# A change to a kernel

A Trainium2 kernel in raw Bass. Each change is traced through the code before it is run; then its result is given, and at the end why.

## The inputs

From the reference program:

~~~python
D_MODEL = 1024
BATCH = 1
SEQ = 1024
DEPTH = 1
DEC_BATCH = 8
DEC_SEQ = 4
PAST_LEN = 4096
PAGE_SIZE = 128
C_CONV = D_MODEL
CONV_WIDTH = 31
N_HEADS = 8
QK_NOPE = 128
QK_ROPE = 64
V_DIM = 128
Q_LORA = 384
KV_LORA = 256
ROPE_THETA = 10000.0
Q_BLOCK = 128
ATTN_SCALE = (QK_NOPE + QK_ROPE) ** -0.5
D_FF = 2816
FFN_CONV_WIDTH = 3
DN_ALPHA = (2.0 * DEPTH) ** 0.25
DN_BETA = (8.0 * DEPTH) ** -0.25
LN_EPS = 1e-5
RMS_EPS = 1e-6
SPLIT_Q = 2 * C_CONV
SPLIT_KV = SPLIT_Q + Q_LORA
SPLIT_KR = SPLIT_KV + KV_LORA
SPLIT_GATE = SPLIT_KR + QK_ROPE
IN_WIDTH = SPLIT_GATE + 2 * D_MODEL
POOL_NUM, POOL_DEN = 5, 4
kernel_name = 'hybrid_conformer_mla_convffn_deepnorm_step'
~~~

The reference program's inputs, by name, type and shape:

~~~text
x_prompt: float32 [1, 1024, 1024]
x_sample: float32 [8, 4, 1024]
cache_kv_latent: float32 [1, 320, 128, 256]
cache_k_rope: float32 [1, 320, 128, 64]
state_conv: float32 [1, 8, 30, 1024]
state_ffn_conv: float32 [1, 8, 2, 5632]
page_table: int32 [8, 32]
w_in: float32 [1, 1024, 4800]
b_in: float32 [1, 4800]
conv_dw_w: float32 [1, 31, 1024]
conv_dw_b: float32 [1, 1024]
conv_ln_g: float32 [1, 1024]
conv_ln_b: float32 [1, 1024]
w_conv_out: float32 [1, 1024, 1024]
q_norm_g: float32 [1, 384]
w_uq: float32 [1, 384, 1536]
kv_norm_g: float32 [1, 256]
w_uk: float32 [1, 256, 8, 128]
w_uv: float32 [1, 256, 8, 128]
w_mla_out: float32 [1, 1024, 1024]
w_mix_out: float32 [1, 1024, 1024]
ln1_g: float32 [1, 1024]
ln1_b: float32 [1, 1024]
w_up: float32 [1, 1024, 5632]
ffn_dw_w: float32 [1, 3, 5632]
ffn_dw_b: float32 [1, 5632]
w_down: float32 [1, 2816, 1024]
ln2_g: float32 [1, 1024]
ln2_b: float32 [1, 1024]
~~~

## The kernel

This version passes the check below. Parts that the changes do not touch are left out, as marked.

~~~python
from contextlib import ExitStack
import numpy as np
import concourse.bass as bass
from concourse import mybir
F32 = mybir.dt.float32
F32R = mybir.dt.float32r
BF16 = mybir.dt.bfloat16
I32 = mybir.dt.int32
ALU = mybir.AluOpType
ACT = mybir.ActivationFunctionType
AX = mybir.AxisListType
P = 128
D = 1024
S = 1024
NB, NT = 8, 4
NS = NB * NT
T = S + NS
CW = 31
FW = 3
H = 8
DN, DR, DV = 128, 64, 128
QL, KL = 384, 256
PAST, PAGE = 4096, 128
# ... lines 24 to 32 left out
NEG = -1.0e30
MT = D // P
CH = T // 3
KT = D // P
FT = F // P
HALO = CW - 1
KEEP = HALO + NS
V_A, V_GL, V_Q, V_KV, V_KR = 0, 8, 16, 19, 21
V_GA, V_GB, V_CB, V_LG, V_LB, V_QG, V_KG, V_FB = 22, 30, 38, 46, 54, 62, 65, 67
# ... lines 42 to 44 left out
def program(nc, A, O):
    ctx = ExitStack()
    with ctx:
        base0 = (nc.sbuf_base + 63) // 64 * 64
        top = nc.sbuf_usable_end
        def at(name, shape, dt, off):
            size = int(np.prod(shape[1:])) * (2 if dt == BF16 else 4)
            assert base0 + off + size <= top, (name, base0 + off + size, top)
            return nc.alloc_sbuf_tensor_at(name, shape, dt, offset=base0 + off)
        def sem(name):
            return ctx.enter_context(nc.semaphore(name))
        ident = at("ident", [P, P], F32, 0)
        maskc = at("maskc", [P, P], F32, 512)
        ones = at("ones", [P, P], F32, 1024)
# ... lines 59 to 64 left out
        RAW, HL = 2, 4
        R0 = 4480
        wraw = at("wraw", [P, RAW, D], F32, R0)
# ... lines 68 to 73 stand in the diff
        u = at("u", [P, MT, T], F32, R1 + 2 * XB)
        sl = at("sl", [P, MT, T], F32R, R1 + 2 * XB)
        sh = at("sh", [P, MT, T], F32R, R1 + 3 * XB)
        Y = R1 + 3 * XB
# ... lines 78 to 84 left out
        Z = R1 + 4 * XB
# ... lines 86 to 95 left out
        psx = [ctx.enter_context(nc.psum_tensor(f"ps{n}", [P, 3, 512], F32)) for n in "ab"]
        pst = ctx.enter_context(nc.psum_tensor("pst", [P, 2, 512], F32))
# ... lines 98 to 116 left out
        rk = at("rk", [P, T], F32, X0 + 63360)
# ... lines 118 to 120 left out
        U0 = X0 + 2 * XB
# ... lines 122 to 130 left out
        knh = at("knh", [P, S], F32R, U0 + 50176)
        knl = at("knl", [P, S], F32R, U0 + 54272)
        vh = at("vh", [P, 8, P], F32R, U0 + 58368)
        vl = at("vl", [P, 8, P], F32R, U0 + 62464)
        pbuf = [at(f"pbuf{j}", [P, S], F32, Z + 16896 + j * 4096) for j in range(2)]
# ... lines 136 to 170 stand in the diff
        mgl = at("mgl", [P, MT, T], F32R, X0 + 3 * XB)
        mt = (stat, s1)
        res = at("res", [P, MT, T], F32, X0)
        frows = at("frows", [NB * (FW - 1), 2 * F], F32, X0 + XB)
        pfx = at("pfx", [P, 2 * FT, NB, FW - 1], F32, Z + 25344)
# ... lines 176 to 250 left out
        pv_done = sem("pv_done")
        o_read = sem("pv_read")
        smp_in = sem("sample_tables_in")
        idx_done = sem("page_rows_known")
# ... lines 255 to 280 stand in the diff
        vl_done = sem("v_lo_done")
        gm_in = [sem(f"gate_b_and_merged_a_in{j}") for j in range(2)]
# ... lines 283 to 314 left out
        y_b = sem("ln2_bias_done")
        y_out = [sem(f"y_out{j}") for j in range(4)]
# ... lines 317 to 328 stand in the diff
            ring[name] = (j, uses[j])
            uses[j] += 1
        U1A = list(uses)
        uses = [uses[0] + 2 * MT, uses[1] + 2 * MT]
        for k, name in enumerate(("kv0", "kv1", "mean", "kr", "q0", "var", "q1", "q2", "ya0", "ya1",
# ... lines 334 to 367 left out
        w_in_v = A["w_in"].rearrange("l (k p) c -> p (l k) c", p=P)
        w_co_v = A["w_conv_out"].rearrange("l (k p) c -> p (l k) c", p=P)
        def slot3(t, n):
            return t[:, n % t.shape[1], :].rearrange("p (k c) -> p k c", c=P)
        def split(x):
# ... lines 373 to 378 stand in the diff
            for t in range(4):
                sp.dma_start(xrow[t][:, :], A["x_prompt"][0, t * P:(t + 1) * P, :]).then_inc(x_in[t], 16)
                if t == 0:
                    sp.dma_start(ident[:, :], A["c_ident"]).then_inc(c_in, 16)
            for t in range(4, 9):
                sp.wait_ge(x_hi, t - 3)
                if t < 8:
                    sp.dma_start(xrow[t % 4][:, :], A["x_prompt"][0, t * P:(t + 1) * P, :]).then_inc(x_in[t % 4], 16)
                else:
                    sp.dma_start(xrow[0][0:NS, :], A["x_sample"].rearrange("b t c -> (b t) c")).then_inc(x_in[0], 16)
            sp.dma_start(maskc[:, :], A["c_mask"]).then_inc(c2_in, 16)
            def load(n, src):
                sp.wait_ge(lo_done, n + 1)
                sp.dma_start(slot3(wraw, n % RAW), src).then_inc(raw_in[n % RAW], 16)
# ... lines 393 to 437 left out
            with sp.Fori(0, H) as h:
                sp.wait_ge(lo_done, 2 * h + (N2 + 1))
                s0, s1_ = slot3(wraw, N2), slot3(wraw, N2 + 1)
                sp.dma_start(s0[:, 0:3, :], uq[:, :, bass.ds(h * HQ, DN)]).then_inc(raw_in[0], 16)
                for c, w, f in kr_parts:
                    sp.dma_start(s0[:, 3:6, c:c + w], uq[:, :, bass.ds(h * HQ + (DN + f), w)]).then_inc(hq_in, 16)
                sp.dma_start(s0[:, 6:8, :], uk[:, :, bass.ds(h * DN, DN)]).then_inc(hq_in, 16)
                sp.wait_ge(lo_done, 2 * h + (N2 + 2))
                sp.dma_start(s1_[:, 0:2, :], uv[:, :, bass.ds(h * DV, DV)]).then_inc(raw_in[1], 16)
# ... lines 447 to 449 left out
            def w_next(n):
# ... lines 451 to 454 left out
                else:
                    c = ((n - N5) // 2) * P + ((n - N5) % 2) * F
                    load(n, w_up_v[:, :, c:c + P])
            def merge_in(m):
                sp.dma_start(tmp[m % 2][:, :], gb_d[m]).then_inc(gm_in[m % 2], 16)
# ... lines 460 to 466 stand in the diff
                sp.wait_ge(stg_out[j], 16 * (MT + 4))
            merge_in(0)
            merge_in(1)
            for m in range(MT):
                w_next(N3 + m + 2)
# ... lines 472 to 476 left out
            sp.dma_start(frows[:, :], A["state_ffn_conv"][0].rearrange("b t c -> (b t) c")).then_inc(fr_in, 16)
# ... lines 478 to 483 left out
            def ffn_load(g, kind):
                n, ns = blk(g, kind)
                sp.wait_ge(lo_done, n + 1)
                if kind in (DOWN0, DOWN1):
                    cols = slice(0, D // 2) if kind == DOWN0 else slice(D // 2, D)
                    rows_ = slice(FT - 2, FT) if g == "last" else bass.ds(g[0] * 4 + 2 * g[1], 2)
                    dst = wraw[:, ns % RAW, :].rearrange("p (k c) -> p k c", k=2)
# ... lines 491 to 508 left out
            for t in range(9):
                n = P if t < 8 else NS
                sp.wait_ge(y_b, t + 1)
                dst = O["y_p"][0, t * P:(t + 1) * P, :] if t < 8 else O["y_s"].rearrange("b t c -> (b t) c")
# ... lines 513 to 522 left out
        def _(act):
# ... lines 524 to 551 left out
            with act.Fori(0, MT // 2) as i:
                for s in range(2):
                    m = 2 * i + s
                    for t in range(4):
# ... lines 556 to 559 left out
                        if t == 0:
# ... lines 561 to 566 left out
                            nc.scalar.activation(split(g_ext[s][:, HALO:]), acc(0), ACT.Identity,
                                                 bias=vec[:, bass.ds(m + V_A, 1)]).then_inc(free[0], 1)
                        elif t == 1:
                            act.wait_ge(w_used, 4 * m + (HL + 2))
                            nc.scalar.activation(split(sg[s][:, :]), acc(1), ACT.Sigmoid,
                                                 bias=vec[:, bass.ds(m + V_GL, 1)]).then_inc(free[1], 1)
# ... lines 573 to 720 left out
            def act_head(h, s, more):
                for i in range(10):
                    if i < 8:
# ... lines 724 to 726 left out
                        src = psx[i % 2][:, :, :].rearrange("p b n -> p (b n)")[:, 0:n]
                        nc.scalar.activation(pbuf[i % 2][:, 0:n], src, ACT.Exp, bias=nmx[:, i:i + 1],
                                             accum_out=rs[:, i:i + 1]).then_inc(free[i % 2], 1)
# ... lines 730 to 741 left out
                    if i >= 3 and i % 2 == 1:
                        a_ = (i - 3) // 2
                        act.wait_ge(pv_done, 4 * h + (a_ + 2))
                        nc.scalar.activation(vt[:, bass.ds(h, 1), a_ * 2 * P:(a_ + 1) * 2 * P].rearrange("p o n -> p (o n)"),
                                             psx[a_ % 2][:, 2, 0:2 * P], ACT.Copy).then_inc(o_read, 1)
# ... lines 747 to 751 left out
            act.sem_inc(o_read, 2)
            act_project(0, 0)
            act_values(0, 0)
            with act.Fori(0, H // 2 - 1) as i:
                for s in range(2):
                    act_head(2 * i + s, s, True)
            act_head(H - 2, 0, True)
# ... lines 759 to 789 stand in the diff
            act.wait_ge(vs_read, 1)
            for m in range(MT):
                nc.scalar.activation(vth[:, m, :], vt[:, m, :], ACT.Copy).then_inc(vh_done, 1)
            for m in range(MT):
                hi(N3 + m + 2)
# ... lines 795 to 811 left out
            for m in range(MT):
                act.wait_ge(l1_n, m + 1)
                nc.scalar.activation(res[:, m, :], res[:, m, :], ACT.Identity, scale=vec[:, V_L1G + m:V_L1G + m + 1],
                                     bias=vec[:, V_L1B + m:V_L1B + m + 1]).then_inc(l1_x, 1)
# ... lines 816 to 831 left out
            def act_ffn(g):
                for kind in kinds(g):
# ... lines 834 to 849 left out
                    new = ue[v][:, FW - 1 + S:].rearrange("p (b t) -> p b t", t=NT)
# ... lines 851 to 882 left out
        def _(pool):
# ... lines 884 to 889 left out
            def lo(n):
                pool.wait_ge(hi_done, n + 1)
                nc.gpsimd.tensor_tensor(wlo[:, n % HL, :], wraw[:, n % RAW, :], whi[:, n % HL, :].bitcast(F32),
                                        ALU.subtract).then_inc(lo_done, 1)
            with pool.Fori(0, MT) as m:
                for t in range(4):
                    pool.wait_ge(hi_done, 4 * m + (t + 1))
                    nc.gpsimd.tensor_tensor(wlo[:, t, :], wraw[:, t % RAW, :], whi[:, t, :].bitcast(F32),
                                            ALU.subtract).then_inc(lo_done, 1)
# ... lines 899 to 902 left out
            with pool.Fori(0, H // 2) as i:
                for s in range(2):
                    for v, w in ((0, D), (1, 2 * P)):
                        n = N2 + 2 * s + v
                        pool.wait_ge(hi_done, 4 * i + (n + 1))
# ... lines 908 to 934 stand in the diff
                for kind in kinds(g):
                    n, ns = blk(g, kind)
                    pool.wait_ge(hi_done, n + 3)
                    nc.gpsimd.tensor_tensor(wlo[:, (ns + 2) % HL, :], wraw[:, (ns + 2) % RAW, :],
                                            whi[:, (ns + 2) % HL, :].bitcast(F32), ALU.subtract).then_inc(lo_done, 1)
# ... lines 940 to 944 left out
            for t in range(9):
                n = P if t < 8 else NS
                pool.wait_ge(y_g, t + 1)
                nc.gpsimd.tensor_tensor(yrow[t % 4][0:n, :], yrow[t % 4][0:n, :], b2[0:n, :], ALU.add).then_inc(y_b, 1)
        @block.vector
        def _(dve):
            nc.vector.memset(ones[:, :], 1.0).then_inc(ones_set, 1)
            nc.vector.memset(s1[:, :], 0.0)
            dve.sem_inc(free[0], 1)
            dve.sem_inc(free[1], 1)
            dve.sem_inc(conv_done, 2)
            for t in range(9):
                n = P if t < 8 else NS
                src = psx[t % 2][:, 0:2, :].rearrange("p b (k n) -> p (b k) n", n=P)[:, :, 0:n]
# ... lines 959 to 1114 left out
            def dve_head(h, s, more):
                for i in range(9):
                    if i:
# ... lines 1118 to 1122 left out
                        nc.vector.tensor_scalar(pbuf[q % 2][:, 0:n], pbuf[q % 2][:, 0:n], rr[:, q:q + 1], None,
                                                ALU.mult).then_inc(p_done, 1)
                    if i < 8:
                        dve.wait_ge(s_done, 8 * h + (i + 1))
                        src = psx[i % 2][:, :, :].rearrange("p b n -> p (b n)")[:, 0:(i + 1) * P]
                        nc.vector.reduce_max(nmx[:, i:i + 1], src, axis=AX.X, negate=True).then_inc(mx_done, 1)
# ... lines 1129 to 1141 left out
            dve.sem_inc(pt_lo, 2)
            dve.wait_ge(orow_r, 10)
# ... lines 1144 to 1151 stand in the diff
                    dve_head(2 * i + s, s, True)
            dve_head(H - 2, 0, True)
# ... lines 1154 to 1232 stand in the diff
                                        ).then_inc(vl_done, 1)
            def merged_lo(m):
                dve.wait_ge(mh_done, m + 1)
                nc.vector.tensor_tensor(mgl[:, m, :], mt[m % 2][:, :], mgh[:, m, :].bitcast(F32), ALU.subtract
                                        ).then_inc(ml_done, 1)
            for m in range(MT):
                dve.wait_ge(w_used, N3 + m + HL + 1)
# ... lines 1240 to 1246 left out
                nc.vector.tensor_tensor(mt[m % 2][:, :], mt[m % 2][:, :], stg[m % 2][:, :], ALU.add).then_inc(mg_done, 1)
# ... lines 1248 to 1283 left out
            def ffn_conv(g, kind):
# ... lines 1285 to 1288 left out
                bias = vec[:, V_FB + f:V_FB + f + 1] if g == "first" else vec[:, bass.ds(f + V_FB, 1)]
# ... lines 1290 to 1294 left out
                for part_ in range(2):
                    if part_:
                        dve.wait_ge(se_set, 2 * q + (2 if v else 1))
                    for k in range(FW):
                        h = h_s if part_ else h_p
                        src = se[v][:, :, k:k + NT] if part_ else ue[v][:, k:k + S]
# ... lines 1301 to 1386 left out
        def _(pe):
# ... lines 1388 to 1485 left out
            def mm3(out, pairs, first=True, last=True):
                steps = [(w, x) for wh, wl, xh_, xl_ in pairs for w, x in ((wh, xh_), (wh, xl_), (wl, xh_))]
# ... lines 1488 to 1566 left out
            pe.sem_inc(t_done, 3)
            pe.sem_inc(pv_done, 1)
            pe_project(0, 0)
            pe_values(0, 0)
            with pe.Fori(0, H // 2 - 1) as i:
                for s in range(2):
# ... lines 1573 to 1580 stand in the diff
                if r >= 2:
                    pe.wait_ge(ql_r, r - 1)
                for v in range(4):
                    h, k = 2 * r + v // 2, v % 2
                    last = nc.tensor.transpose(pst[:, r % 2, v * P:(v + 1) * P], wukp[:, k, h * DN:(h + 1) * DN], ident[:, :])
# ... lines 1586 to 1590 left out
            for k in range(2):
                for h in range(H):
# ... lines 1593 to 1677 stand in the diff
                                            ol[:, k, :, h * NT:(h + 1) * NT], start=k == 0, stop=k == 1)
            last.then_inc(vs_done, 1)
            for m in range(MT):
                weighed(N3 + m, f"mla{m}", vth, vtl, vl_done if m == 0 else None)
# ... lines 1682 to 1757 left out
def constants():
# ... lines 1759 to 1762 left out
    rope = np.concatenate([cos, cos, -sin, sin], 0)
    mask = np.where(np.arange(P)[None, :] > np.arange(P)[:, None], NEG, 0.0).astype(np.float32)
    new = np.full((NS, NB, H, NT), NEG, np.float32)
    for b in range(NB):
# ... lines 1767 to 1775 stand in the diff
    nc = _bacc.Bacc("TRN2", target_bir_lowering=False, num_devices=1)
    arrays, ins, outs = {}, {}, {}
# ... lines 1778 to 1788 left out
~~~

## The check

Each version is built for the chip and then run in the instruction-level simulator with its race detector on. The run must end, and the outputs must be finite and agree with the reference within bounds. A version can fail by a data race, a semaphore race, a deadlock, NaN or inf, wrong values, a read of memory that it has not written, or a refusal by the build. The simulator fills memory that was never written with NaN and refuses most reads of bytes that still belong to an earlier tile.

## Change 1, to the kernel above

~~~diff
--- before.py
+++ after.py
@@ -68,6 +68,12 @@
         whi = at("whi", [P, HL, D], F32R, R0 + 8192)
         wlo = at("wlo", [P, HL, D], F32R, R0 + 24576)
         R1 = R0 + 40960
+        N1B = 4 * MT
+        N1C = N1B + 6
+        N2 = N1C + MT
+        N3 = N2 + 2 * H
+        N4 = N3 + MT
+        N5 = N4 + MT
         XB = MT * T * 4
         xh = at("xh", [P, MT, T], F32R, R1)
         xl = at("xl", [P, MT, T], F32R, R1 + XB)
@@ -136,35 +142,39 @@
         qsn = at("qsn", [P, H, NS], F32, Z + 25088)
         qsr = at("qsr", [P, H, NS], F32, Z + 26112)
         cnr = at("cnr", [NS, KL], F32, Z + 27136)
-        mnew = at("mnew", [NS, NB, H * NT], F32, Z + 28160)
+        mnew = at("mnew", [H * NT, NB, NS], F32, Z + 28160)
         cnT = at("cnT", [P, 2, NS], F32, Z + 29184)
         krT = at("krT", [DR, NS], F32, Z + 29440)
-        idx = at("idx", [P, NB, 5], I32, Z + 29568)
+        idx = at("idx", [P, NB, 4], I32, Z + 29568)
         ptb = at("ptb", [P, NB], I32, Z + 29728)
-        part = at("part", [P, 5], F32, Z + 29760)
+        part = at("part", [P, 4], F32, Z + 29760)
         nmx = at("nmx", [P, 8], F32, Z + 29792)
         rs = at("rs", [P, 8], F32, Z + 29824)
         rr = at("rr", [P, 8], F32, Z + 29856)
         HT = H * NT
         NTL = PAST // P
         cb = [at(f"cb{j}", [P, NTL, KL], F32, X0 + j * 32768) for j in range(2)]
-        kb = [at(f"kb{j}", [P, NTL, DR], F32, Z + j * 8192) for j in range(2)]
+        A0 = U0 + XB
+        rk2 = [at(f"rk{j}", [P, 512], F32R, A0 + j * 2048) for j in range(2)]
+        px = at("px", [P, NTL, HT], F32, A0 + 4096)
+        kb = at("kb", [P, NTL, DR], F32, A0 + 8192)
+        sc = [at(f"sc{j}", [HT, PAST + NS], F32, A0 + 16384 + j * 16512) for j in range(2)]
+        qc = [at(f"qc{j}", [P, 6, P], F32R, A0 + 49408 + j * 3072) for j in range(2)]
+        qall = at("qall", [P, 3, NB, HT], F32, A0 + 55552)
+        orw = at("orw", [HT, KL], F32, Z + 29888)
+        qcf = [at(f"qcf{j}", [P, 3, HT], F32, Z + 30912 + j * 384) for j in range(2)]
+        mxc = [at(f"mxc{j}", [HT, 9], F32, Z + 31680 + j * 64) for j in range(2)]
+        nms = at("nms", [HT, 2], F32, Z + 31808)
+        rsu = at("rsu", [HT, 2], F32, Z + 31840)
+        ris = at("ris", [HT, 2], F32, Z + 31872)
+        pn = at("pn", [NS, HT], F32, Z + 31904)
+        assert N3 % HL == 2
+        cth = [whi[:, j, :].rearrange("p (k n) -> p k n", k=2) for j in range(2)]
+        ctl = [wlo[:, j, :].rearrange("p (k n) -> p k n", k=2) for j in range(2)]
         wukp = at("wukp", [P, 2, H * DN], F32, X0 + 32768)
-        wukT = at("wukT", [P, H, 2, P], F32, Z + 16384)
+        wukT = at("wukT", [P, H, 2, P], F32, A0 + 16384)
         ol = at("ol", [P, 2, NB, HT], F32, X0 + 65536)
-        ct = [at(f"ct{j}", [P, 8, P], F32, U0 + 33792 + j * 4096) for j in range(2)]
-        rt = at("rt", [P, 4, P], F32, U0 + 41984)
-        px = [at(f"px{j}", [P, NTL, HT], F32, U0 + 44032 + j * 4096) for j in range(2)]
-        wuvp = at("wuvp", [P, 2, H * DV], F32, U0 + 52224)
-        qall = at("qall", [P, 4, NB, HT], F32, U0 + 60416)
-        qcur = [at(f"qcur{j}", [P, 4, HT], F32, U0 + 64512 + j * 512) for j in range(2)]
-        m1 = at("m1", [P, HT], F32, U0 + 65536)
-        bcs = at("bcs", [P, HT], F32, U0 + 65664)
-        rs1 = at("rs1", [P, HT], F32, U0 + 65792)
-        rb = at("rb", [P, HT], F32, U0 + 65920)
-        dg = at("dg", [HT, HT], F32, U0 + 66048)
-        sn = at("sn", [NS, HT], F32, U0 + 66176)
-        mxr = at("mxr", [HT, 1], F32, U0 + 66304)
+        wuvp = at("wuvp", [P, 2, H * DV], F32, A0 + 16384)
         vth = at("vth", [P, MT, T], F32R, X0)
         vtl = at("vtl", [P, MT, T], F32R, X0 + XB)
         mgh = at("mgh", [P, MT, T], F32R, U0)
@@ -255,26 +265,29 @@
         wuk_in = sem("w_uk_in")
         wuv_in = sem("w_uv_in")
         c_in_q = [[sem(f"cache{j}_in{g}") for g in range(4)] for j in range(2)]
-        k_in = [sem(f"cache_rope{j}_in") for j in range(2)]
+        k_in = [sem(f"cache_rope_in{g}") for g in range(4)]
         ql_t = sem("w_uk_transposed")
         ql_r = sem("w_uk_read")
         ql_p = sem("q_latent_done")
         ql_c = sem("q_latent_read")
         qc_done = sem("sample_queries_set")
         ct_done = sem("cache_transposed")
-        ct_c = sem("cache_latent_read")
-        ct_k = sem("cache_rope_read")
+        kr_h = sem("cache_rope_hi_done")
+        kr_l = sem("cache_rope_lo_done")
+        ct_h = sem("cache_latent_hi_done")
+        ct_l = sem("cache_latent_lo_done")
         sc_done = sem("sample_scores_done")
-        new_done = sem("new_scores_done")
-        m1_done = sem("lane_max_done")
-        mt_done = sem("lane_max_transposed")
-        dg_done = sem("max_diagonal")
-        bc_done = sem("max_broadcast")
-        sub_done = sem("scores_shifted")
+        sc_c = sem("sample_scores_copied")
+        mx_c = sem("chunk_max_done")
+        mf_done = sem("sample_max_done")
         ex_done = sem("sample_exp_done")
-        rs_done = sem("lane_sums_done")
-        spv_done = sem("sample_pv_done")
-        ol_done = sem("sample_out_done")
+        nw_done = sem("new_scores_done")
+        nw_read = sem("new_scores_read")
+        spt_done = sem("sample_prob_transposed")
+        spt_e = sem("sample_prob_read")
+        pn_e = sem("new_prob_read")
+        spv_done = sem("sample_pv_steps")
+        or_done = sem("sample_out_scaled")
         vs_done = sem("sample_v_done")
         vs_read = sem("sample_v_read")
         vh_done = sem("v_hi_done")
@@ -317,12 +330,6 @@
         kf_t = sem("ffn_rows_transposed")
         kf_r = sem("ffn_rows_read")
         ffn_out = sem("ffn_state_out")
-        N1B = 4 * MT
-        N1C = N1B + 6
-        N2 = N1C + MT
-        N3 = N2 + 2 * H
-        N4 = N3 + MT
-        N5 = N4 + MT
         uses = [5, 4]
         ring = {}
         def take(name, j):
@@ -373,6 +380,9 @@
             return x.rearrange("p (c n) -> p c n", n=CH)
         gate_cols = (0, D, C_G + D, C_G)
         kr_parts = ((0, 64, 0), (64, 32, 32), (96, 32, 0))
+        def place(j, g):
+            return (j + g + (g >= 2)) % 2
+        W = psx[1][:, 2, :]
         block = ctx.enter_context(nc.Block())
         @block.sync
         def _(sp):
@@ -460,7 +470,7 @@
                 sp.dma_start(stg[m % 2][:, :], ma_d[m]).then_inc(gm_in[m % 2], 16)
             w_next(N3)
             w_next(N3 + 1)
-            sp.wait_ge(spv_done, NB + 2)
+            sp.wait_ge(vs_done, 1)
             sp.wait_ge(ma_out[0], 16 * (MT // 2 + 1))
             sp.wait_ge(ma_out[1], 16 * (MT // 2 + 1))
             for j in range(2):
@@ -759,31 +769,51 @@
             act_head(H - 1, 1, False)
             act.wait_ge(pv_done, 4 * H + 1)
             act.dma_start(wukp[:, :, :], A["w_uk"][0].rearrange("(k p) h n -> p k (h n)", p=P)).then_inc(wuk_in, 16)
-            act.dma_start(wuvp[:, :, :], A["w_uv"][0].rearrange("(k p) h n -> p k (h n)", p=P)).then_inc(wuv_in, 16)
             hi(N3)
             hi(N3 + 1)
             for r in range(4):
                 act.wait_ge(ql_t, r + 1)
                 nc.scalar.activation(wukT[:, 2 * r:2 * r + 2, :, :].rearrange("p h k n -> p (h k n)"),
                                      pst[:, r % 2, :], ACT.Copy).then_inc(ql_r, 1)
-            def act_sample(b, j, first):
+            def evac_hi(b, j, g, first):
+                act.wait_ge(ct_done, 8 * b + (g + 1))
+                if g >= 2 or not first:
+                    act.wait_ge(sc_done, 8 * b + (g - 1))
+                nc.scalar.activation(rk2[g % 2][0:DR, :], psx[0][0:DR, 2, :], ACT.Copy).then_inc(kr_h, 1)
+                nc.scalar.activation(cth[g % 2], psx[place(j, g)][:, 0:2, :], ACT.Copy).then_inc(ct_h, 1)
+            def copy_scores(b, j, g):
+                act.wait_ge(sc_done, 8 * b + (g + 1))
+                nc.scalar.activation(sc[j][:, g * 512:(g + 1) * 512], pst[0:HT, g % 2, :], ACT.Copy).then_inc(sc_c, 1)
+            def act_exp(b, j):
+                act.wait_ge(mf_done, 2 * b + 2)
+                act.wait_ge(sc_c, 8 * b + 8)
+                nc.scalar.activation(sc[j][:, :], sc[j][:, :], ACT.Exp, bias=nms[:, j:j + 1], accum_out=rsu[:, j:j + 1]
+                                     ).then_inc(ex_done, 1)
+            def prob_read(b, x):
+                act.wait_ge(spt_done, b + 1)
+                nc.scalar.activation(px[:, :, :].rearrange("p t q -> p (t q)").rearrange("p (b n) -> p b n", b=2),
+                                     psx[x][:, 0:2, :], ACT.Copy).then_inc(spt_e, 1)
+            def act_sample(b, j, first=False):
                 for g in range(8):
-                    act.wait_ge(ct_done, 8 * b + (g + 1))
-                    act.wait_ge(sc_done, 8 * b + (g + 1))
-                    nc.scalar.activation(ct[g % 2][:, 0:8, :].rearrange("p (b k) n -> p b (k n)", b=2),
-                                         psx[g % 2][:, 0:2, :], ACT.Copy).then_inc(ct_c, 1)
-                    if g == 1 and not first:
-                        act_exp(b - 1, 1 - j)
-            def act_exp(b, j):
-                act.wait_ge(sub_done, 3 * b + 4)
-                nc.scalar.activation(px[j][:, :, :], px[j][:, :, :], ACT.Exp).then_inc(ex_done, 1)
-                nc.scalar.activation(sn[:, :], sn[:, :], ACT.Exp).then_inc(ex_done, 1)
+                    evac_hi(b, j, g, first)
+                    if g == 1:
+                        if not first:
+                            act_exp(b - 1, 1 - j)
+                        copy_scores(b, j, 0)
+                        if not first:
+                            prob_read(b - 1, (j + 2) % 2)
+                    elif g > 1:
+                        copy_scores(b, j, g - 1)
+                copy_scores(b, j, 7)
+            act.wait_ge(ql_p, 1)
             act_sample(0, 0, True)
             with act.Fori(0, NB // 2 - 1) as i:
-                act_sample(2 * i + 1, 1, False)
-                act_sample(2 * i + 2, 0, False)
-            act_sample(NB - 1, 1, False)
+                act_sample(2 * i + 1, 1)
+                act_sample(2 * i + 2, 0)
+            act_sample(NB - 1, 1)
+            act.dma_start(wuvp[:, :, :], A["w_uv"][0].rearrange("(k p) h n -> p k (h n)", p=P)).then_inc(wuv_in, 16)
             act_exp(NB - 1, 1)
+            prob_read(NB - 1, 0)
             act.wait_ge(vs_done, 1)
             nc.scalar.activation(vt[:, :, S:], pst[:, 0, 0:H * NS].rearrange("p (h n) -> p h n", h=H), ACT.Copy
                                  ).then_inc(vs_read, 1)
@@ -908,27 +938,29 @@
                         nc.gpsimd.tensor_tensor(wlo[:, n % HL, 0:w], wraw[:, v, 0:w],
                                                 whi[:, n % HL, 0:w].bitcast(F32), ALU.subtract).then_inc(lo_done, 1)
             kv_rows = A["cache_kv_latent"].rearrange("l g (a r) c -> (l g a) (r c)", r=8)
-            kr_rows = A["cache_k_rope"].rearrange("l g (a r) c -> (l g a) (r c)", r=32)
-            def gather(b, j):
-                pool.indirect_dma_start(kb[j][:, :, :].rearrange("p t c -> p (t c)"), None, kr_rows,
-                                        bass.IndirectOffsetOnAxis(ap=idx[:, b, 4:5], axis=0)
-                                        ).then_inc(k_in[j], 16)
-                for g in range(4):
-                    pool.indirect_dma_start(cb[j][:, 8 * g:8 * g + 8, :].rearrange("p t c -> p (t c)"), None, kv_rows,
-                                            bass.IndirectOffsetOnAxis(ap=idx[:, b, g:g + 1], axis=0)
-                                            ).then_inc(c_in_q[j][g], 16)
-            pool.wait_ge(idx_done, 5)
+            kr_rows = A["cache_k_rope"].rearrange("l g (a r) c -> (l g a) (r c)", r=8)
+            def gather(b, g):
+                pool.indirect_dma_start(kb[:, 8 * g:8 * g + 8, :].rearrange("p t c -> p (t c)"), None, kr_rows,
+                                        bass.IndirectOffsetOnAxis(ap=idx[:, b, g:g + 1], axis=0)).then_inc(k_in[g], 16)
+                if b >= 2:
+                    pool.wait_ge(spv_done, 6 * (b - 2) + (2, 3, 4, 6)[g])
+                pool.indirect_dma_start(cb[b % 2][:, 8 * g:8 * g + 8, :].rearrange("p t c -> p (t c)"), None, kv_rows,
+                                        bass.IndirectOffsetOnAxis(ap=idx[:, b, g:g + 1], axis=0)
+                                        ).then_inc(c_in_q[b % 2][g], 16)
+            pool.wait_ge(idx_done, 4)
             pool.wait_ge(s_done, 8 * H)
+            pool.wait_ge(pv_done, 4 * H + 1)
             pool.wait_ge(orow_out[0], 32 * 5)
             pool.wait_ge(orow_out[1], 32 * 4)
+            for g in range(4):
+                gather(0, g)
             lo(N3)
             lo(N3 + 1)
-            gather(0, 0)
             pool.wait_ge(ql_t, 4)
-            gather(1, 1)
-            for b in range(2, NB):
-                pool.wait_ge(spv_done, b + 1)
-                gather(b, b % 2)
+            for b in range(1, NB):
+                for g in range(4):
+                    pool.wait_ge(ct_done, 8 * (b - 1) + 2 * g + 2)
+                    gather(b, g)
             for n in range(N3 + 2, N5 + 2):
                 lo(n)
             def pool_ffn(g):
@@ -1144,8 +1176,8 @@
             dve_project(0, 0)
             dve_values(0, 0)
             dve.wait_ge(smp_in, 16 * 3)
-            for g in range(5):
-                nc.vector.tensor_scalar(idx[:, :, g], ptb[:, :], 16.0 if g < 4 else 4.0, part[:, g:g + 1],
+            for g in range(4):
+                nc.vector.tensor_scalar(idx[:, :, g], ptb[:, :], 16.0, part[:, g:g + 1],
                                         ALU.mult, ALU.add).then_inc(idx_done, 1)
             with dve.Fori(0, H // 2 - 1) as i:
                 for s in range(2):
@@ -1154,79 +1186,81 @@
             dve_head(H - 1, 1, False)
             dve.wait_ge(pv_done, 4 * H + 1)
             hbt = lambda x: x.rearrange("p (h b t) -> p b h t", h=H, b=NB)
-            for r in range(2):
-                rows_ = slice(r * DR, (r + 1) * DR)
-                nc.vector.memset(qall[rows_, 3 - r, :, :], 0.0)
-                nc.vector.tensor_copy(qall[rows_, 2 + r, :, :].rearrange("p b (h t) -> p b h t", h=H),
-                                      qsr[rows_, :, :].rearrange("p h n -> p (h n)").rearrange(
-                                          "p (h b t) -> p b h t", h=H, b=NB)).then_inc(ql_c, 1)
+            nc.vector.tensor_copy(qall[:, 2, :, :].rearrange("p b (h t) -> p b h t", h=H),
+                                  hbt(qsr[:, :, :].rearrange("p h n -> p (h n)"))).then_inc(ql_c, 1)
+            for j in range(2):
+                nc.vector.tensor_scalar(qc[j][:, :, HT:], ident[:, HT:].unsqueeze(1).to_broadcast([P, 6, P - HT]), 0.0,
+                                        None, ALU.mult).then_inc(qc_done, 1)
             dve.wait_ge(ql_p, 1)
             for k in range(2):
                 nc.vector.tensor_copy(qall[:, k, :, :].rearrange("p b (h t) -> p b h t", h=H),
                                       hbt(psx[0][:, 0, k * H * NS:(k + 1) * H * NS])).then_inc(ql_c, 1)
-            tq = lambda x: x.rearrange("p b n -> p (b n)").rearrange("p (t q) -> p t q", q=HT)
-            W = psx[1][:, 2, :]
-            def rope_evac(b, g):
-                dve.wait_ge(ct_done, 8 * b + (2 * g + 1))
-                dve.wait_ge(sc_done, 8 * b + (2 * g + 2))
-                nc.vector.tensor_copy(rt[:, :, :], psx[0][:, 2, :].rearrange("p (k n) -> p k n", n=P)).then_inc(ct_k, 1)
-            def lane_max(b):
-                dve.wait_ge(sc_done, 8 * b + 10)
-                nc.vector.reduce_max(m1[:, :], tq(pst[:, :, :]).rearrange("p t q -> p q t"), axis=AX.X).then_inc(m1_done, 1)
-                dve.wait_ge(new_done, b + 1)
-                nc.vector.tensor_tensor(sn[:, :], W[0:NS, 256:256 + HT],
-                                        mnew[:, bass.ds(b, 1), :].rearrange("p o n -> p (o n)"), ALU.add).then_inc(m1_done, 1)
-                dve.wait_ge(m1_done, 3 * b + 2)
-                nc.vector.tensor_tensor(m1[0:NS, :], m1[0:NS, :], sn[:, :], ALU.max).then_inc(m1_done, 1)
-            def shift(b, j):
-                dve.wait_ge(mt_done, b + 1)
-                nc.vector.reduce_max(mxr[:, :], W[0:HT, 288:416], axis=AX.X).then_inc(dg_done, 1)
-                dve.wait_ge(dg_done, 2 * b + 1)
-                nc.vector.tensor_scalar(dg[:, :], ident[0:HT, 0:HT], mxr[:, 0:1], None, ALU.mult).then_inc(dg_done, 1)
-                dve.wait_ge(bc_done, b + 1)
-                nc.vector.tensor_copy(bcs[:, :], W[:, 0:HT]).then_inc(sub_done, 1)
-                dve.wait_ge(sub_done, 3 * b + 2)
-                dve.wait_ge(spv_done, b + 1)
-                nc.vector.tensor_tensor(px[j][:, :, :], tq(pst[:, :, :]),
-                                        bcs[:, :].unsqueeze(1).to_broadcast([P, NTL, HT]), ALU.subtract
-                                        ).then_inc(sub_done, 1)
-                nc.vector.tensor_tensor(sn[:, :], sn[:, :], bcs[0:NS, :], ALU.subtract).then_inc(sub_done, 1)
-            def lane_sums(b, j):
-                dve.wait_ge(ex_done, 2 * b + 2)
-                nc.vector.reduce_sum(rs1[:, :], px[j][:, :, :].rearrange("p t q -> p q t"), axis=AX.X).then_inc(rs_done, 1)
-                dve.wait_ge(rs_done, 2 * b + 1)
-                nc.vector.tensor_tensor(rs1[0:NS, :], rs1[0:NS, :], sn[:, :], ALU.add).then_inc(rs_done, 1)
-            def normalise(b):
-                dve.wait_ge(spv_done, b + 3)
-                nc.vector.reciprocal(rb[:, :], W[:, 32:32 + HT]).then_inc(ol_done, 1)
-                dve.wait_ge(ol_done, 2 * b + 2)
-                nc.vector.tensor_tensor(ol[:, :, bass.ds(b, 1), :].rearrange("p k o n -> p k (o n)"),
-                                        W[:, 64:64 + 2 * HT].rearrange("p (k n) -> p k n", k=2),
-                                        rb[:, :].unsqueeze(1).to_broadcast([P, 2, HT]), ALU.mult).then_inc(ol_done, 1)
-            def dve_sample(b, j, first):
-                nc.vector.tensor_copy(qcur[j][:, :, :], qall[:, :, bass.ds(b, 1), :].rearrange("p k o n -> p k (o n)")
-                                      ).then_inc(qc_done, 1)
-                rope_evac(b, 0)
+            def queries(b, j):
+                src = qall[:, :, bass.ds(b, 1), :].rearrange("p k o n -> p k (o n)")
+                nc.vector.tensor_copy(qc[j][:, 0:3, 0:HT], src).then_inc(qc_done, 1)
+                dve.wait_ge(qc_done, 3 * b + 3)
+                nc.vector.tensor_tensor(qc[j][:, 3:6, 0:HT], src, qc[j][:, 0:3, 0:HT].bitcast(F32), ALU.subtract
+                                        ).then_inc(qc_done, 1)
+                nc.vector.tensor_copy(qcf[j][:, :, :], src).then_inc(qc_done, 1)
+            def out_read(b):
+                nc.vector.tensor_copy(ol[:, :, bass.ds(b, 1), :].rearrange("p k o n -> p k (o n)"),
+                                      W[:, 320:320 + 2 * HT].rearrange("p (k n) -> p k n", k=2))
+            def evac_lo(j, b, g):
+                dve.wait_ge(kr_h, 8 * b + (g + 1))
+                nc.vector.tensor_tensor(rk2[g % 2][DR:P, :], psx[0][0:DR, 2, :], rk2[g % 2][0:DR, :].bitcast(F32),
+                                        ALU.subtract).then_inc(kr_l, 1)
+                dve.wait_ge(ct_h, 8 * b + (g + 1))
+                nc.vector.tensor_tensor(ctl[g % 2], psx[place(j, g)][:, 0:2, :], cth[g % 2].bitcast(F32),
+                                        ALU.subtract).then_inc(ct_l, 1)
+            def chunk_max(b, j, g):
+                dve.wait_ge(sc_c, 8 * b + (g + 1))
+                nc.vector.reduce_max(mxc[j][:, g:g + 1], sc[j][:, g * 512:(g + 1) * 512], axis=AX.X).then_inc(mx_c, 1)
+            def scale_out(b, j):
+                dve.wait_ge(spv_done, 6 * b + 6)
+                nc.vector.tensor_scalar(orw[:, :], W[0:HT, 0:KL], ris[:, j:j + 1], None, ALU.mult).then_inc(or_done, 1)
+            def inverse_sum(b, j):
+                dve.wait_ge(spt_done, b + 1)
+                nc.vector.reciprocal(ris[:, j:j + 1], rsu[:, j:j + 1])
+                nc.vector.tensor_copy(pn[:, :], W[0:NS, 288:288 + HT]).then_inc(pn_e, 1)
+            def dve_sample(b, j, first=False, second=False, last=False):
+                dve.wait_ge(nw_done, b + 1)
+                if not (first or second):
+                    out_read(b - 2)
+                nc.vector.tensor_tensor(sc[j][:, PAST:], W[0:HT, 256:256 + NS],
+                                        mnew[:, bass.ds(b, 1), :].rearrange("p o n -> p (o n)"), ALU.add
+                                        ).then_inc(nw_read, 1)
+                for g in range(8):
+                    evac_lo(j, b, g)
+                    if g:
+                        chunk_max(b, j, g - 1)
+                    if g == 1 and not first:
+                        inverse_sum(b - 1, 1 - j)
+                if not last:
+                    queries(b + 1, 1 - j)
+                chunk_max(b, j, 7)
+                dve.wait_ge(nw_read, b + 1)
+                nc.vector.reduce_max(mxc[j][:, 8:9], sc[j][:, PAST:], axis=AX.X).then_inc(mf_done, 1)
+                dve.wait_ge(mf_done, 2 * b + 1)
+                dve.wait_ge(mx_c, 8 * b + 8)
+                nc.vector.reduce_max(nms[:, j:j + 1], mxc[j][:, :], axis=AX.X, negate=True).then_inc(mf_done, 1)
                 if not first:
-                    shift(b - 1, 1 - j)
-                rope_evac(b, 1)
-                if not first:
-                    lane_sums(b - 1, 1 - j)
-                    normalise(b - 1)
-                rope_evac(b, 2)
-                rope_evac(b, 3)
-                lane_max(b)
-            dve.sem_inc(sub_done, 1)
-            dve.sem_inc(ol_done, 1)
-            dve.wait_ge(ql_c, 4)
-            dve_sample(0, 0, True)
-            with dve.Fori(0, NB // 2 - 1) as i:
-                dve_sample(2 * i + 1, 1, False)
-                dve_sample(2 * i + 2, 0, False)
-            dve_sample(NB - 1, 1, False)
-            shift(NB - 1, 1)
-            lane_sums(NB - 1, 1)
-            normalise(NB - 1)
+                    scale_out(b - 1, 1 - j)
+            dve.wait_ge(ql_c, 3)
+            queries(0, 0)
+            dve_sample(0, 0, first=True)
+            dve_sample(1, 1, second=True)
+            with dve.Fori(1, NB // 2 - 1) as i:
+                dve_sample(2 * i, 0)
+                dve_sample(2 * i + 1, 1)
+            dve_sample(NB - 2, 0)
+            dve_sample(NB - 1, 1, last=True)
+            dve.wait_ge(nw_done, NB + 1)
+            out_read(NB - 2)
+            inverse_sum(NB - 1, 1)
+            scale_out(NB - 1, 1)
+            dve.wait_ge(nw_done, NB + 2)
+            nc.vector.tensor_copy(ol[:, :, NB - 1, :], W[:, 320:320 + 2 * HT].rearrange("p (k n) -> p k n", k=2)
+                                  ).then_inc(nw_read, 1)
             for m in range(MT):
                 dve.wait_ge(vh_done, m + 1)
                 nc.vector.tensor_tensor(vtl[:, m, :], vt[:, m, :], vth[:, m, :].bitcast(F32), ALU.subtract
@@ -1573,8 +1607,6 @@
                     pe_head(2 * i + s, s, True)
             pe_head(H - 2, 0, True)
             pe_head(H - 1, 1, False)
-            pe.sem_inc(sc_done, 2)
-            pe.sem_inc(spv_done, 2)
             pe.wait_ge(wuk_in, 16)
             pe.wait_ge(pt_lo, 12 * H + 2)
             for r in range(4):
@@ -1593,85 +1625,96 @@
                     last = nc.tensor.matmul(psx[0][:, 0, (k * H + h) * NS:(k * H + h + 1) * NS], wukT[:, h, k, :],
                                             qsn[:, h, :], start=True, stop=True)
             last.then_inc(ql_p, 1)
-            pe.wait_ge(ql_c, 4)
-            W = psx[1][:, 2, :]
-            def turn(b, j, g):
+            pe.wait_ge(ql_c, 3)
+            def head(b, j, new=True, out=True):
+                if out:
+                    pe.wait_ge(or_done, b - 1)
+                if new:
+                    pe.wait_ge(qc_done, 3 * b + 5)
+                    dst = W[0:HT, 256:256 + NS]
+                    for k in range(2):
+                        nc.tensor.matmul(dst, qcf[j][:, k, :], cnT[:, k, :], start=k == 0, stop=False)
+                    last = nc.tensor.matmul(dst, qcf[j][0:DR, 2, :], krT[:, :], start=False, stop=True)
+                if out:
+                    for k in range(2):
+                        last = nc.tensor.transpose(W[:, 320 + k * HT:320 + (k + 1) * HT], orw[:, k * P:(k + 1) * P],
+                                                   ident[0:HT, 0:HT])
+                last.then_inc(nw_done, 1)
+            def turn(b, j, g, first, half):
                 if g % 2 == 0:
-                    pe.wait_ge(c_in_q[j][g // 2], (b // 2) * 16 + 16 if isinstance(b, int) else half(b, j) * 16 + 16)
-                if g == 0:
-                    pe.wait_ge(k_in[j], (b // 2) * 16 + 16 if isinstance(b, int) else half(b, j) * 16 + 16)
-                dst = psx[g % 2]
-                for v in range(4 if g % 2 == 0 else 0):
-                    nc.tensor.transpose(psx[0][:, 2, v * P:(v + 1) * P],
-                                        kb[j][:, 4 * g + 2 * v:4 * g + 2 * v + 2, :].rearrange("p t c -> p (t c)"),
-                                        ident[:, :])
+                    pe.wait_ge(c_in_q[j][g // 2], 16 * half + 16)
+                    pe.wait_ge(k_in[g // 2], 16 * b + 16)
+                if g == 3 and not first:
+                    pe.wait_ge(spt_e, b)
+                elif g >= 2 or not first:
+                    pe.wait_ge(ct_l, 8 * b + (-1, 0, 2, 1, 3, 4, 5, 6)[g])
+                dst = psx[place(j, g)]
                 for v in range(4):
                     for k in range(2):
-                        last = nc.tensor.transpose(dst[:, k, v * P:(v + 1) * P],
-                                                   cb[j][:, 4 * g + v, k * P:(k + 1) * P], ident[:, :])
+                        if v == 3 and k == 1:
+                            if g or not first:
+                                pe.wait_ge(kr_l, 8 * b + g)
+                            if g == 2 and not first:
+                                pe.wait_ge(ex_done, b)
+                                pe.wait_ge(nw_read, b + 1)
+                        nc.tensor.transpose(dst[:, k, v * P:(v + 1) * P], cb[j][:, 4 * g + v, k * P:(k + 1) * P], ident[:, :])
+                for v in range(4):
+                    last = nc.tensor.transpose(psx[0][0:DR, 2, v * P:(v + 1) * P], kb[:, 4 * g + v, :], ident[:, :])
                 last.then_inc(ct_done, 1)
-            def scores(b, j, g):
-                pe.wait_ge(ct_c, 8 * b + (g + 1))
-                pe.wait_ge(ct_k, 4 * b + (g // 2 + 1))
-                if g == 0:
-                    pe.wait_ge(qc_done, b + 1)
-                for v in range(4):
-                    t = 4 * g + v
-                    out = pst[:, t // 16, (t % 16) * HT:(t % 16 + 1) * HT]
-                    for k in range(2):
-                        nc.tensor.matmul(out, ct[g % 2][:, 4 * k + v, :], qcur[j][:, k, :],
-                                         start=k == 0, stop=False)
-                    last = nc.tensor.matmul(out, rt[:, 2 * (g % 2) + v // 2, :], qcur[j][:, 2 + v % 2, :],
-                                            start=False, stop=True)
+            def scores(b, j, g, first):
+                pe.wait_ge(kr_l, 8 * b + (g + 1))
+                pe.wait_ge(ct_l, 8 * b + (g + 1))
+                if g >= 2 or not first:
+                    pe.wait_ge(sc_c, 8 * b + (g - 1))
+                out = pst[:, g % 2, :]
+                q = qc[j]
+                steps = [(q[:, k, :], cth[g % 2][:, k, :]) for k in range(2)]
+                steps += [(q[:, k, :], ctl[g % 2][:, k, :]) for k in range(2)]
+                steps += [(q[:, 3 + k, :], cth[g % 2][:, k, :]) for k in range(2)]
+                steps += [(q[:, 2, :], rk2[g % 2][:, :]), (q[:, 5, :], rk2[g % 2][:, :])]
+                for k, (w, x) in enumerate(steps):
+                    last = nc.tensor.matmul(out, w, x, start=k == 0, stop=k == len(steps) - 1)
                 last.then_inc(sc_done, 1)
-            def new_scores(b, j):
-                pe.wait_ge(ol_done, 2 * b + 1)
-                out = W[0:NS, 256:256 + HT]
-                for k in range(2):
-                    nc.tensor.matmul(out, cnT[:, k, :], qcur[j][:, k, :], start=k == 0, stop=False)
-                nc.tensor.matmul(out, krT[:, :], qcur[j][0:DR, 2, :], start=False, stop=True
-                                 ).then_inc(new_done, 1)
-            def maxima(b):
-                pe.wait_ge(m1_done, 3 * b + 3)
-                nc.tensor.transpose(W[0:HT, 288:416], m1[:, :], ident[:, :]).then_inc(mt_done, 1)
-                pe.wait_ge(dg_done, 2 * b + 2)
-                nc.tensor.matmul(W[:, 0:HT], ones[0:HT, :], dg[:, :], start=True, stop=True).then_inc(bc_done, 1)
-            def values(b, j):
-                pe.wait_ge(rs_done, 2 * b + 2)
-                nc.tensor.matmul(W[:, 32:32 + HT], ones[:, :], rs1[:, :], start=True, stop=True)
-                for k in range(2):
-                    out = W[:, 64 + k * HT:64 + (k + 1) * HT]
-                    for t in range(NTL):
-                        nc.tensor.matmul(out, cb[j][:, t, k * P:(k + 1) * P], px[j][:, t, :], start=t == 0, stop=False)
-                    last = nc.tensor.matmul(out, cnr[:, k * P:(k + 1) * P], sn[:, :], start=False, stop=True)
+            def prob_turn(b, j, x):
+                for t in range(NTL):
+                    nc.tensor.transpose(psx[x][:, t // 16, (t % 16) * HT:(t % 16 + 1) * HT], sc[j][:, t * P:(t + 1) * P],
+                                        ident[0:HT, 0:HT])
+                nc.tensor.transpose(W[0:NS, 288:288 + HT], sc[j][:, PAST:], ident[0:HT, 0:HT]).then_inc(spt_done, 1)
+            def values(b, j, v):
+                if v == 0:
+                    pe.wait_ge(spt_e, b + 1)
+                    pe.wait_ge(pn_e, b + 1)
+                for t in range(6 * v, min(6 * v + 6, NTL + 1)):
+                    w, x = (px[:, t, :], cb[j][:, t, :]) if t < NTL else (pn[:, :], cnr[:, :])
+                    last = nc.tensor.matmul(W[0:HT, 0:KL], w, x, start=t == 0, stop=t == NTL)
                 last.then_inc(spv_done, 1)
-            def pe_sample(b, j, first):
-                turn(b, j, 0)
-                turn(b, j, 1)
-                if not first:
-                    maxima(b - 1)
-                    pe.wait_ge(sub_done, 3 * (b - 1) + 3)
+            def pe_sample(b, j, half, first=False, second=False):
+                head(b, j, out=not (first or second))
+                turn(b, j, 0, first, half)
+                turn(b, j, 1, first, half)
                 for g in range(8):
-                    scores(b, j, g)
+                    scores(b, j, g, first)
+                    if g >= 2 and not first:
+                        values(b - 1, 1 - j, g - 2)
                     if g + 2 < 8:
-                        turn(b, j, g + 2)
-                    if g == 1 and not first:
-                        values(b - 1, 1 - j)
-                new_scores(b, j)
-            half_of = {}
-            def half(b, j):
-                return half_of[j]
-            pe_sample(0, 0, True)
-            with pe.Fori(0, NB // 2 - 1) as i:
-                half_of[1], half_of[0] = i, i + 1
-                pe_sample(2 * i + 1, 1, False)
-                pe_sample(2 * i + 2, 0, False)
-            pe_sample(NB - 1, 1, False)
-            maxima(NB - 1)
-            values(NB - 1, 1)
+                        turn(b, j, g + 2, first, half)
+                    if g == 0 and not first:
+                        prob_turn(b - 1, 1 - j, j)
+            pe.wait_ge(qc_done, 5)
+            pe_sample(0, 0, 0, first=True)
+            pe_sample(1, 1, 0, second=True)
+            with pe.Fori(1, NB // 2) as i:
+                pe_sample(2 * i, 0, i)
+                pe_sample(2 * i + 1, 1, i)
+            head(NB, 0, new=False)
+            pe.wait_ge(ct_l, 8 * NB)
+            pe.wait_ge(ex_done, NB)
+            prob_turn(NB - 1, 1, 0)
+            for v in range(6):
+                values(NB - 1, 1, v)
+            head(NB + 1, 1, new=False)
             pe.wait_ge(wuv_in, 16)
-            pe.wait_ge(ol_done, 2 * NB + 1)
-            pe.wait_ge(sub_done, 3 * NB + 1)
+            pe.wait_ge(nw_read, NB + 1)
             for h in range(H):
                 for k in range(2):
                     last = nc.tensor.matmul(pst[:, 0, h * NS:(h + 1) * NS], wuvp[:, k, h * DV:(h + 1) * DV],
@@ -1767,9 +1810,9 @@
         for t in range(NT):
             new[b * NT:b * NT + t + 1, b, :, t] = 0.0
     a = np.arange(P)[:, None] % 4
-    part = np.concatenate([4 * a + np.arange(4)[None, :], a], 1)
+    part = 4 * a + np.arange(4)[None, :]
     return {"c_ident": np.eye(P, dtype=np.float32), "c_mask": mask, "c_rope": rope,
-            "c_new": new.reshape(NS, NB, H * NT), "c_part": part.astype(np.float32)}
+            "c_new": np.ascontiguousarray(new.reshape(NS, NB, H * NT).T), "c_part": part.astype(np.float32)}
 def kernel(**inputs):
     import concourse.bacc as _bacc
     from concourse.bass_utils import run_bass_kernel_spmd as _run
~~~

### Trace

1. The hunks, in order.
- `N1B`..`N5` move up; `N3` = 62.
- Buffers: `mnew` transposed; `idx`, `part` 4 wide; new `rk2`, `px`, one `kb`, `sc[0..1]`, `qc`, `qall` at `A0`; `orw`..`pn` from `Z+29888`; `cth`/`ctl` alias `whi`/`wlo` slots 0, 1; `wukT`, `wuvp` at `A0+16384`.
- Semaphores: `k_in` per quarter; new `kr_h`, `kr_l`, `ct_h`, `ct_l`, `sc_c`, `mx_c`, `mf_done`, `nw_done`, `nw_read`, `spt_done`, `spt_e`, `pn_e`, `or_done`.
- Old `N` definitions removed.
- `place(j, g)`; `W` = `psx[1]` bank 2.
- SP waits on `vs_done`.
- ACT: `evac_hi`, `copy_scores`, `act_exp`, `prob_read`, later `wuvp` load.
- Pool: quarter gathers.
- DVE: four index columns; new sample loop and tail.
- PE: presets of `sc_done`, `spv_done` dropped; `head`, `turn`, `scores`, `prob_turn`, `values`, tail.
- Constants: `part`, `c_new` transposed.

2. Space. `R1` = 4480+40960 = 45440, `XB` = 33792, `Z` = 180608. `pn` ends at `Z+31904+128` = 212640. The Trainium skill, SBUF — State Buffer, gives about 208 KiB usable, 212992 bytes, leaving 352. The exact `top` is not printed.

3. Aliases. `sc[1]` ends at `A0+49408`, where `qc` starts; `qall` spans 55552..58624. The line for `X0` is left out, so the relation of `A0` to `Z` cannot be formed. DVE, Pool and ACT each pass `pv_done >= 33` before their first write there. `wuvp` covers the first 2048 columns of `sc[0]`; its last reader is `prob_turn(6)`, and ACT passes `spt_done >= 7` in `prob_read(6)` before issuing the load. 62 % 4 = 2, so `hi`/`lo(N3)`, `(N3+1)` take slots 2, 3, clear of `cth`/`ctl`.

4. First writers. `qc[j][:, :, HT:]` is zeroed for both j (`qc_done` = 2). `queries(0)` copies (3), waits `3*0+3`, subtracts (4), fills `qcf` (5); PE waits `3*b+5`. For b = 7 the pair is 24 and 26. `rk2` rows 0:64 come from ACT, rows 64:128 from DVE, both before `kr_l >= 8b+g+1`. That subtract has one PSUM input and one SBUF input, which is legal. `mxc` gets eight chunk columns plus column 8 before `mx_c >= 8b+8`.

5. Gathers. `kb` quarter g is read by turns 2g, 2g+1; the refill waits `ct_done >= 8(b-1)+2g+2`. `cb` quarter g ends at tile 7, 15, 23, 31, read in `values` step 1, 2, 3, 5, giving counts 2, 3, 4, 6, exactly the tuple. With no preset, `spv_done` is 6 after batch 0, the wait for b = 2, g = 3. `cb[1]` over `wukp` waits `ql_t >= 4`. Each `k_in[g]` has one DMA in flight; PE waits 16, 32, ..128.

6. Banks 0:2 of `psx`. j = 0 gives 0,1,1,0,1,0,1,0; j = 1 the complement. Turn 2 reuses turn 1's tensor: `ct_l >= 8b+2`. `prob_turn` takes `psx[j]`, freed by `ct_l >= 8b+1` in `scores(0)`. Turn 3 follows `spt_e >= b` (b = 0: `ct_l >= 1`). Turns 4..7 wait 3..6, their predecessors two back. The next batch's turns 0, 1 reuse those of turns 6, 7: `8b-1`, `8b`. Every reuse has its wait. The rope bank is rewritten only after `kr_l >= 8b+g`, and `pst[g%2]` after `sc_c >= 8b+g-1`.

7. Is there a cycle at b = 1? Turn 2 needs `ex_done >= 1`, `kr_l >= 10`, `nw_read >= 2`. ACT reaches `act_exp(0)` after `evac_hi(1)`, needing `ct_done >= 10` and `mf_done >= 2`, both earlier. DVE's `inverse_sum(0)` waits `spt_done >= 1`, which PE gives right after turn 2. Turn 3 needs `spt_e >= 1` and `kr_l >= 11`, which follow from that. The chain advances.

8. Values. The old code multiplied `qsr` rows 64:128 against a second key tile, so they repeat rows 0:64; the two rope steps give (qh+ql)·(kh+kl). `c_new` becomes [HT, NB, NS], matching `mnew`. The `values` group in `W[0:HT, 0:KL]` opens at t = 0 and closes at t = 32 with no other start in that bank between, since `head` and `prob_turn` lie outside it.

9. Bank `W` inside the loop. PE writes it in `head`, `prob_turn` and `values`; DVE reads it in `out_read`, the mask add, the `pn` copy and `scale_out`. `head(b)` waits `or_done >= b-1`; `head(1)` waits `qc_done >= 8`, raised after the b = 0 add. `values` waits `pn_e`. `prob_turn` stands behind `pe.wait_ge(nw_read, b + 1)`, raised by the add that follows `out_read(b - 2)` on DVE. That line keeps the probability transpose away from both reads.

10. Bank `W` in the tail. PE runs `head(NB, 0, new=False)` (`nw_done` = 9), then `pe.wait_ge(ct_l, 8 * NB)`, `pe.wait_ge(ex_done, NB)`, `prob_turn(NB - 1, 1, 0)`, whose last transpose writes `W[0:NS, 288:288 + HT]`. DVE runs `dve.wait_ge(nw_done, NB + 1)`, then `out_read(NB - 2)`, reading `W[:, 320:384]` on all partitions, quadrant 0 included. Does anything order the two? `out_read` carries no increment. `ct_l` = 64 comes from `evac_lo(7, 7)`, earlier on DVE. `ex_done` = 8 follows `mf_done >= 16`, raised before `scale_out(6)` and so before `out_read(6)`. The next DVE increment, `pn_e`, itself waits `spt_done >= 8`, after the write. The `nw_read` guard of step 9 lives in `turn`, which the tail never calls. The Trainium skill, PSUM — Partial Sum Buffer, states that two engines on one bank and quadrant collide even on disjoint columns. The PE write and the DVE read share `psx[1]` bank 2, partitions 0:32, unordered.

11. Rest of the tail. `head(9)` waits `or_done >= 8`; the final copy raises `nw_read` to 9, the value PE awaits. `pst` bank 0 is free, as `ex_done >= 8` follows `sc_c >= 64`. SP's `vs_done` wait is later than the one it replaces.

12. Weighing. Counts, initial writes and arithmetic close. One unordered pair remains, the tail conflict of step 10. The missing order is there on every schedule, although the 4128-element exp tends to separate the two in time, so a detector going by actual overlap or by bytes could let it through. The thin space margin is a lesser risk that would strike earlier. The forecast is a PSUM bank conflict reported as a data race.

Verdict before the run: it fails with a data race (chance of passing: 36 in 100).

### Result

The version failed with a data race.

~~~text
PsumBankConflict: PSUM bank conflict (core 0): PE WRITE(psb) and the earlier DVE READ(psb) both use PSUM bank 5, partitions 0-31, and nothing orders them: the earlier instruction is DVE instruction #1269 and engine PE is only synchronized with DVE instructions through #1268.
Prior Instruction I-4910 : DVE TensorCopy wait:S[new_scores_done]>=9 out=[dt.float32@ol_156_set+192:[[512, 128], [256, 2], [1, 32]]] in=[dt.float32@psb_set+1344:[[1536, 128], [1, 64]]] 
Current Instruction I-10065 :  PE Matmult out=[dt.float32@psb_set+1312:[[1536, 32], [1, 32]]] in=[dt.float32@ident_49_set:[[128, 32], [1, 32]], dt.float32@sc1_141_set+4096:[[4128, 32], [1, 32]]] start_tensor_calc=True stop_tensor_calc=True is_transpose=True tile_size=(32, 32) tile_position=(0, 0)  update:S[sample_prob_transposed]++1
~~~

## Trying a fix

Step 10 found this fault: the message's DVE read at `psb_set+1344` (1024+320) is tail `out_read(NB - 2)`, behind `new_scores_done` >= 9; the PE write at +1312 (1024+288) is the last transpose of `prob_turn(NB - 1, 1, 0)`. A repair can make PE wait for that read.

~~~diff
--- before.py
+++ after.py
@@ -1204,6 +1204,6 @@
                 nc.vector.tensor_copy(qcf[j][:, :, :], src).then_inc(qc_done, 1)
             def out_read(b):
-                nc.vector.tensor_copy(ol[:, :, bass.ds(b, 1), :].rearrange("p k o n -> p k (o n)"),
-                                      W[:, 320:320 + 2 * HT].rearrange("p (k n) -> p k n", k=2))
+                return nc.vector.tensor_copy(ol[:, :, bass.ds(b, 1), :].rearrange("p k o n -> p k (o n)"),
+                                             W[:, 320:320 + 2 * HT].rearrange("p (k n) -> p k n", k=2))
             def evac_lo(j, b, g):
                 dve.wait_ge(kr_h, 8 * b + (g + 1))
@@ -1256,5 +1256,5 @@
             dve_sample(NB - 1, 1, last=True)
             dve.wait_ge(nw_done, NB + 1)
-            out_read(NB - 2)
+            out_read(NB - 2).then_inc(nw_read, 1)
             inverse_sum(NB - 1, 1)
             scale_out(NB - 1, 1)
@@ -1710,4 +1710,5 @@
             pe.wait_ge(ct_l, 8 * NB)
             pe.wait_ge(ex_done, NB)
+            pe.wait_ge(nw_read, NB + 1)
             prob_turn(NB - 1, 1, 0)
             for v in range(6):
@@ -1715,5 +1716,5 @@
             head(NB + 1, 1, new=False)
             pe.wait_ge(wuv_in, 16)
-            pe.wait_ge(nw_read, NB + 1)
+            pe.wait_ge(nw_read, NB + 2)
             for h in range(H):
                 for k in range(2):
~~~

The loop leaves `nw_read` at 8; the tail read makes it 9, which PE awaits before `prob_turn`, and the final copy makes it 10, awaited before the value matmuls. No cycle arises: `head(NB, 0, new=False)` raises `nw_done` to 9 before PE waits, and `scale_out(6)` needs only steps PE has already issued. No space is added. The remaining risk is a later fault that this one hid, in the tail or the left-out parts. Chance of passing: 86 in 100.

The patched version passed the check.

The run confirms that the patched version passes the whole check, so no second fault shows in the simulator; it was not run on a chip. The patch cures the fault: DVE's read now raises a count that PE awaits before writing the bank. It orders a little more than the fault needs, since the 32 transposes of `prob_turn` into `psx[0]` wait too, though they do not touch `W`. A wait just before its last transpose would be narrower.

## Why change 1 failed

The rule comes from the Trainium skill, PSUM — Partial Sum Buffer: two engines must not use one bank and quadrant at once, even on disjoint columns. Inside the loop, `pe.wait_ge(nw_read, b + 1)` in `turn` protected this pair, because the mask add that raises `nw_read` follows `out_read(b - 2)` on DVE.

On a chip, an overlap raises `PSUM_COLLISION` and can corrupt the read; only timing separates the two (not run).

The trace in hindsight. Steps 9 and 10 decided it and hold: the loop has the `nw_read` guard and the tail lacks it. Step 10 omitted `or_done` >= 7, likely PE's latest synchronisation with DVE; it also precedes `out_read(6)`, so the finding stands. Step 12's doubt is settled: the detector goes by bank and ordering, not by bytes or actual overlap. The space doubt of step 2 is settled, since the build succeeded. Step 2 lacked `top` and left out `base0`, which `at` adds to every offset, so its 352 bytes are approximate. Step 3 lacked `X0`, and step 8 inferred the rows of `qsr` from the old code; the patched version passes in the simulator with those lines unchanged. The trace named no second fault, and the run showed none.

To carry over. When a pipelined loop gets a hand-written tail, list the waits that lived in helpers the tail does not call. For each PSUM bank that two engines share, check that every access by one is covered by an increment, its own or that of a later compute instruction or drain on the same engine, that the other engine awaits, directly or through a third engine, before its next access to that bank and quadrant, whatever the columns.
